# A change to a kernel

A Trainium2 kernel in Tile. Each change is traced through the code before it is run; then its result is given, and at the end why.

## The inputs

From the reference program:

~~~python
D_MODEL = 2048
BATCH = 1
SEQ = 256
DEPTH = 2
N_EVEN = (DEPTH + 1) // 2
N_ODD = DEPTH // 2
BLOCK = 128
ROPE_THETA = 10000.0
NORM_EPS = 1e-6
A_HEAD_DIM = 128
A_HEADS = D_MODEL // 2 // A_HEAD_DIM
A_WIDTH = A_HEADS * A_HEAD_DIM
A_PATTERNS = ((128, 1), (512, 4), (2048, 16))
B_WIDTH = D_MODEL // 2
B_BLOCKS = 8
B_BLOCK_DIM = B_WIDTH // B_BLOCKS
B_CONV = 4
LRU_C = 8.0
EVEN_IN = 3 * A_WIDTH + 2 * B_WIDTH
EVEN_MIX = A_WIDTH + B_WIDTH
C_HEAD_DIM = 64
C_HEADS = D_MODEL // 2 // C_HEAD_DIM
C_KV_HEADS = C_HEADS // 8
C_GROUP = C_HEADS // C_KV_HEADS
C_WIDTH = C_HEADS * C_HEAD_DIM
C_KV_WIDTH = C_KV_HEADS * C_HEAD_DIM
C_WINDOW = 128
D_WIDTH = D_MODEL // 2
D_GROUP_DIM = 16
D_GROUPS = D_WIDTH // D_GROUP_DIM
D_STATE = 64
ODD_IN = C_WIDTH + 2 * C_KV_WIDTH + D_WIDTH
ODD_MIX = C_WIDTH + D_WIDTH
D_FF = ((8 * D_MODEL // 3 + 127) // 128) * 128
FFN_CONV = 3
kernel_name = 'hybrid_dilated_lru_swa_s5_trunk'
F32 = jnp.float32
~~~

## The kernel

This version passes the check below. Parts that the changes do not touch are left out, as marked.

~~~python
import math
from contextlib import ExitStack
import numpy as np
import concourse.bass as bass
import concourse.tile as tile
from concourse import mybir
from concourse._compat import with_exitstack
F32 = mybir.dt.float32
F32R = mybir.dt.float32r
BF16 = mybir.dt.bfloat16
I32 = mybir.dt.int32
AF = mybir.ActivationFunctionType
ALU = mybir.AluOpType
PSUM = bass.MemoryType.PSUM
P = 128
D = 2048
T = 256
KT = D // P
EPS = 1e-6
NEG = -1.0e30
FLOOR = -3.0e38
DFF = 5504
FT = DFF // P
SEGS = (22, 21)
A_SCALE = 128.0 ** -0.5
C_SCALE = 64.0 ** -0.5
MAGIC = 12582912.0
# ... lines 28 to 32 left out
def split8(n):
    m = -(-n // 8)
    res, o = [], 0
    for j in range(m):
        c = n // m + (j < n % m)
        res.append((o, c))
        o += c
    return res
@with_exitstack
def trunk(ctx: ExitStack, tc: tile.TileContext, a: dict, out: bass.AP):
    nc = tc.nc
    V, S, G, PE, DMA = nc.vector, nc.scalar, nc.gpsimd, nc.tensor, nc.sync
    cst = ctx.enter_context(tc.tile_pool(name="cst", bufs=1))
    sb = ctx.enter_context(tc.tile_pool(name="sb", bufs=1))
    pp = ctx.enter_context(tc.tile_pool(name="pp", bufs=1, space=PSUM))
    uid = [0]
    def nm(s):
        uid[0] += 1
        return f"{s}_{uid[0]}"
    def t1(shape=(P, T), dtype=F32):
        return sb.tile(list(shape), dtype, tag="t1", name=nm("t1"), bufs=16)
    def t2(shape=(P, 512), dtype=F32):
        return sb.tile(list(shape), dtype, tag="t2", name=nm("t2"), bufs=48)
    def sm(shape=(P, 128), dtype=F32):
        return sb.tile(list(shape), dtype, tag="sm", name=nm("sm"), bufs=6)
    def act_tile():
        return t2((P, 2, T), F32R)
    def f32_tiles():
        t = t2((P, 2, T))
        return [t[:, 0, :], t[:, 1, :]]
    def psm():
        return pp.tile([P, 2, T], F32, tag="mm", name=nm("mm"), bufs=2)
    def pss():
        return pp.tile([P, 512], F32, tag="sp", name=nm("sp"), bufs=4)
    def psx():
        return pp.tile([P, 512], F32, tag="sx", name=nm("sx"), bufs=2)
    def const(name, shape, dtype=F32, src=None):
        t = cst.tile(list(shape), dtype, name="c_" + name)
        DMA.dma_start(t, a[name] if src is None else src)
        return t
    def mm(o, l, r, start, stop, **kw):
        PE.matmul(o, l, r, start=start, stop=stop, skip_group_check=True, **kw)
    x = [cst.tile([P, T], F32, name=f"x{i}") for i in range(KT)]
    cond = cst.tile([P, D], F32, name="cond")
    DMA.dma_start(cond, a["c"].to_broadcast([P, D]))
    ada_b = [const(f"ada_b{l}", (P, 96)) for l in range(2)]
    for i in range(KT):
        DMA.dma_start(x[i], a["xT"][:, i, :])
    norm_g = const("norm_g", (P, 5, KT))
    ident = const("ident", (P, P))
    inv = const("inv", (P, 2))
# ... lines 84 to 90 left out
    def load_positions():
        posi = t1(dtype=I32)
        DMA.dma_start(posi, a["positions"].to_broadcast([P, T]))
        return posi
    posi = load_positions()
    ones = cst.tile([P, P], F32, name="ones")
    V.memset(ones, 1.0)
    epsb = cst.tile([P, 1], F32, name="epsb")
    V.memset(epsb, EPS)
    neg1 = cst.tile([P, 1], F32, name="neg1")
# ... lines 101 to 105 left out
        V.scalar_tensor_tensor(th, th, 1.0, cs, op0=ALU.add, op1=ALU.mult)
        V.tensor_scalar_mul(cs, th, 0.5)
    mods = [cst.tile([P, 96], F32, name=f"mods{l}") for l in range(2)]
    def ada_tile(l, j):
        w = sb.tile([P, D], F32, tag="w", name=nm("ada"), bufs=3)
        DMA.dma_start(w, a["adaT"][l, j])
        V.tensor_tensor_reduce(out=w, in0=w, in1=cond, scale=1.0, scalar=0.0, op0=ALU.mult,
                               op1=ALU.add, accum_out=mods[l][:, j:j + 1])
    ada_left = []
    for l, q in ((0, 2), (0, 4), (0, 3), (0, 5), (1, 1), (1, 0), (1, 2), (1, 4), (1, 3), (1, 5)):
        ada_left += [(l, q * KT + i) for i in range(KT)]
    ada_done = [0]
    ada_quota = [0.0]
    def ada_fill(n):
        ada_quota[0] += n
        while ada_quota[0] >= 1.0 and ada_done[0] < len(ada_left):
            ada_quota[0] -= 1.0
            ada_tile(*ada_left[ada_done[0]])
            ada_done[0] += 1
    def ada_upto(n):
        while ada_done[0] < n:
            ada_tile(*ada_left[ada_done[0]])
            ada_done[0] += 1
    def bias_mods(l, q):
        m = mods[l][:, q * KT:(q + 1) * KT]
        V.tensor_tensor(m, m, ada_b[l][:, q * KT:(q + 1) * KT], op=ALU.add)
        return m
    def norm_affine(l, q, g):
        sh = bias_mods(l, q)
        sc = bias_mods(l, q + 1)
        A = cst.tile([P, KT], F32, name=nm("A"))
        V.scalar_tensor_tensor(A, sc, 1.0, norm_g[:, g, :], op0=ALU.add, op1=ALU.mult)
        return A, sh
    def rms():
        acc = t1()
        for i in range(KT):
            if i == 0:
                S.activation(acc, x[i], AF.Square)
            else:
                sq = t1()
                S.activation(sq, x[i], AF.Square)
                V.tensor_tensor(acc, acc, sq, op=ALU.add)
        ps = pss()
        mm(ps[:, :T], ones, acc, True, True)
        rt = t1()
        S.activation(rt, ps[:, :T], AF.Sqrt, bias=epsb, scale=1.0 / D)
        r = t1()
        V.reciprocal(r, rt)
        return r
    def modulated(A, sh):
        r = rms()
        return [modulated_tile(i, r, A, sh) for i in range(KT)]
    def modulated_tile(i, r, A, sh):
        t = t1()
        V.scalar_tensor_tensor(t, x[i], A[:, i:i + 1], r, op0=ALU.mult, op1=ALU.mult)
        o = act_tile()
        S.activation(o[:, 0, :], t, AF.Identity, bias=sh[:, i:i + 1])
        V.scalar_tensor_tensor(o[:, 1, :], t, sh[:, i:i + 1], o[:, 0, :].bitcast(F32),
                               op0=ALU.add, op1=ALU.subtract)
        return o
    def split_to(o, src):
        S.copy(o[:, 0, :], src)
        V.tensor_tensor(o[:, 1, :], src, o[:, 0, :].bitcast(F32), op=ALU.subtract)
    def pieces(src, n):
        w = sb.tile([P, D], F32, tag="w", name=nm("w"), bufs=3)
        DMA.dma_start(w[:, :n], src[:, :n])
        res = []
        for o in range(0, n, 1024):
            m = min(1024, n - o)
            hi = sb.tile([P, 1024], F32R, tag="hi", name=nm("hi"), bufs=4)
            lo = sb.tile([P, 1024], F32R, tag="lo", name=nm("lo"), bufs=4)
            S.copy(hi[:, :m], w[:, o:o + m])
            V.tensor_tensor(lo[:, :m], w[:, o:o + m], hi[:, :m].bitcast(F32), op=ALU.subtract)
            res.append((hi, lo))
        return res
    def group(srcs, acts):
        ps = psm()
        k, nk = 0, sum(n for _, n in srcs)
        for src, n in srcs:
            pc = pieces(src, n * 256)
            for kk in range(n):
                hi, lo = pc[kk // 4]
                xa = acts[k]
                for m in range(2):
                    c = slice((kk % 4) * 256 + m * P, (kk % 4) * 256 + m * P + P)
                    mm(ps[:, m, :], hi[:, c], xa[:, 0, :], k == 0 and m == 0, False)
                    mm(ps[:, m, :], hi[:, c], xa[:, 1, :], False, False)
                    mm(ps[:, m, :], lo[:, c], xa[:, 0, :], False, k == nk - 1)
                k += 1
        return ps
    def group_f32(src, acts):
        ps = psm()
        nk = len(acts)
        w = sb.tile([P, D], F32, tag="w", name=nm("w"), bufs=3)
        DMA.dma_start(w[:, :nk * T], src[:, :nk * T])
        for k in range(nk):
            for m in range(2):
                mm(ps[:, m, :], w[:, k * T + m * P:k * T + m * P + P], acts[k], k == 0 and m == 0, k == nk - 1)
        return ps
    def slab(src, n, xa, first, last, pv, pg):
        w = sb.tile([P, D], F32, tag="w", name=nm("w"), bufs=3)
        DMA.dma_start(w[:, :n], src)
        hl = []
        for o in range(0, n, 1024):
            c = min(1024, n - o)
            hi = sb.tile([P, 1024], F32R, tag="hi", name=nm("hi"), bufs=4)
            lo = sb.tile([P, 1024], F32R, tag="lo", name=nm("lo"), bufs=4)
            S.copy(hi[:, :c], w[:, o:o + c])
            V.tensor_tensor(lo[:, :c], w[:, o:o + c], hi[:, :c].bitcast(F32), op=ALU.subtract)
            hl.append((hi, lo))
        for i, o in enumerate(pv):
            hi, lo = hl[0]
            cs, bs = slice((i // 2) * 512, (i // 2) * 512 + 512), slice((i % 2) * P, (i % 2) * P + P)
            mm(o, xa[:, 0, bs], hi[:, cs], first, False)
            mm(o, xa[:, 1, bs], hi[:, cs], False, False)
            mm(o, xa[:, 0, bs], lo[:, cs], False, last)
        for i, o in enumerate(pg):
            c = i * T + (1024 if pv else 0)
            hi, lo = hl[c // 1024]
            for m in range(2):
                cs = slice(c % 1024 + m * P, c % 1024 + m * P + P)
                mm(o[:, m, :], hi[:, cs], xa[:, 0, :], first and m == 0, False)
                mm(o[:, m, :], hi[:, cs], xa[:, 1, :], False, False)
                mm(o[:, m, :], lo[:, cs], xa[:, 0, :], False, last)
    def out_proj(name, g0, gate, acts, quota, chunked=False):
        f32 = acts[0].dtype == F32
        sp = split8(len(acts))
        for g in range(8):
            srcs = [(a[name][g0 + g * len(sp) + i], n) for i, (_, n) in enumerate(sp)]
            ps = group_f32(srcs[0][0], acts) if f32 else group(srcs, acts)
            for m in range(2):
                i = 2 * g + m
                xi, pi = x[i], ps[:, m, :]
                if chunked:
                    xi, pi = xi.rearrange("p (c j) -> p j c", j=4), pi.rearrange("p (j c) -> p j c", j=4)
                V.scalar_tensor_tensor(xi, pi, gate[:, i:i + 1], xi, op0=ALU.mult, op1=ALU.add)
            ada_fill(quota)
        return g0 + 8 * len(sp)
    def reduce_2pi(ang, tmp):
        V.tensor_scalar(tmp, ang, 1.0 / (2 * math.pi), MAGIC, op0=ALU.mult, op1=ALU.add)
        V.tensor_scalar_sub(tmp, tmp, MAGIC)
        for c in (C1, C2, C3):
            V.scalar_tensor_tensor(ang, tmp, -c, ang, op0=ALU.mult, op1=ALU.add)
    def sin_cos1(sn, cm, ang):
        S.activation(sn, ang, AF.Sin)
        S.activation(cm, ang, AF.Sin, scale=0.5)
        V.scalar_tensor_tensor(cm, cm, -2.0, cm, op0=ALU.mult, op1=ALU.mult)
    r0 = rms()
    A0, sh0 = cst.tile([P, KT], F32, name="A0"), mods[0][:, 0:KT]
    b1 = cst.tile([P, KT], F32, name="b1")
    V.tensor_scalar_add(b1, ada_b[0][:, KT:2 * KT], 1.0)
    def banks():
        return [p.rearrange("p a t -> p (a t)") for p in (psm(), psm())] + [pss() for _ in range(4)] + [psx()]
    ada_first = [(k, q) for k in range(KT) for q in (1, 0)]
    ready = [0]
    def ada_start(n):
        while ready[0] < min(n, 2 * KT):
            k, q = ada_first[ready[0]]
            c = slice(k, k + 1)
            ada_tile(0, q * KT + k)
            if q == 1:
                V.scalar_tensor_tensor(A0[:, c], mods[0][:, KT + k:KT + k + 1], b1[:, c], norm_g[:, 0, c],
                                       op0=ALU.add, op1=ALU.mult)
            else:
                V.tensor_tensor(sh0[:, c], sh0[:, c], ada_b[0][:, c], op=ALU.add)
                h.append(modulated_tile(k, r0, A0, sh0))
            ready[0] += 1
    h = []
    slabs = (("ev_a", 1792, 4, 3), ("ev_b", 1792, 0, 7), ("ev_c", 1536, 0, 6))
    part = []
    for si, (name, n, nv, ng) in enumerate(slabs):
        p = banks()[:nv + ng]
        for k in range(8):
            ada_start(2 * k + 2 if si == 0 else 16 + (8 * (si - 1) + k + 1) * 10 // 16)
            slab(a[name][k], n, h[k], k == 0, k == 7, p[:nv], [b.rearrange("p (a t) -> p a t", a=2) for b in p[nv:]])
        for b in p:
            o = t2()
            S.copy(o, b)
            part.append(o)
    def slab_rest(si):
        name, n, nv, ng = slabs[si]
        p = banks()[:nv + ng]
        for k in range(8, KT):
            ada_start(2 * k + 2)
            slab(a[name][k], n, h[k], k == 8, k == 15, p[:nv], [b.rearrange("p (a t) -> p a t", a=2) for b in p[nv:]])
        res = part[7 * si:7 * si + nv + ng]
        for o, b in zip(res, p):
            V.tensor_tensor(o, b, o, op=ALU.add)
        return res[:nv], [o.rearrange("p (a t) -> p a t", a=2) for o in res[nv:]]
    def rope_tables(i, posi):
        ang, tmp = t1(), t1()
        V.tensor_copy(ang, posi)
        V.tensor_scalar_mul(ang, ang, inv[:, i:i + 1])
        reduce_2pi(ang, tmp)
        sn = cst.tile([P, T], F32, tag="sin", name=f"sin{i}")
        cs = cst.tile([P, T], F32, tag="cos", name=f"cos{i}")
        sin_cos1(sn, cs, ang)
        V.tensor_scalar_add(cs, cs, 1.0)
        V.tensor_scalar_mul(sn, sn, sgn[:, i:i + 1])
        return cs, sn
    def rope(o, src, tab, half):
        cs, sn = tab
        sw = t1()
        for b in range(0, P, 2 * half):
            S.copy(sw[b:b + half, :], src[b + half:b + 2 * half, :])
            S.copy(sw[b + half:b + 2 * half, :], src[b:b + half, :])
        V.tensor_tensor(sw, sw, sn, op=ALU.mult)
        V.tensor_tensor(o, src, cs, op=ALU.mult)
        V.tensor_tensor(o, o, sw, op=ALU.add)
    rope_a = rope_tables(0, posi)
    lam = lru_p[:, 7, :]
    sp2 = cst.tile([P, 8], F32, name="sp2")
    e, q, s1, s2 = (cst.tile([P, 8], F32, name=nm("sp")) for _ in range(4))
    V.tensor_scalar_mul(q, lam, -1.0)
    V.tensor_tensor(e, lam, q, op=ALU.max)
# ... lines 321 to 323 left out
    V.tensor_tensor(s1, e, s2, op=ALU.mult)
    V.tensor_tensor(s2, s1, s1, op=ALU.mult)
    V.tensor_scalar(e, s2, 1.0 / 17, 1.0 / 15, op0=ALU.mult, op1=ALU.add)
    for d in (13, 11, 9, 7, 5, 3, 1):
        V.tensor_tensor(e, e, s2, op=ALU.mult)
        V.tensor_scalar_add(e, e, 1.0 / d)
    V.tensor_tensor(e, e, s1, op=ALU.mult)
    V.tensor_scalar_max(q, q, 0.0)
    V.tensor_scalar_mul(q, q, 0.5)
    V.tensor_tensor(e, e, q, op=ALU.add)
    V.tensor_scalar_mul(sp2, e, 4.0)
    gb2 = cst.tile([P, 2, 8], F32, name="gb2")
    V.tensor_scalar_mul(gb2, lru_p[:, 5:7, :], 0.5)
    s5w = prepare_s5(nc, a, dict(s5c, t1=t1, t2=t2, sm=sm, cst=cst, reduce_2pi=reduce_2pi,
                                 sin_cos1=sin_cos1, nm=nm, ident=ident))
    dp = ctx.enter_context(tc.tile_pool(name="dp", bufs=1, space=bass.MemoryType.DRAM))
    s5d = [[dp.tile([P, 512], F32, name=f"s5_{i}_{j}") for j in range(6)] for i in range(8)]
    for i in range(8):
        DMA.dma_start(s5d[i][5], s5_turn(nc, s5w, i))
    def scores(ps, q, k):
        mm(ps[:, 0:P], q[:, 0:P], k[:, 0:P], True, True)
        mm(ps[:, P:384], q[:, P:T], k[:, 0:T], True, True)
    def masked_max(s, mx, ps, mask):
        for b, c in ((0, slice(0, P)), (1, slice(P, 384))):
            V.tensor_tensor_reduce(out=s[:, c], in0=ps[:, c], in1=mask[:, c], scale=1.0, scalar=FLOOR,
                                   op0=ALU.add, op1=ALU.max, accum_out=mx[:, b:b + 1])
    def weights_T(s, rd):
        for b, c in ((0, slice(0, P)), (1, slice(P, 384))):
            V.tensor_scalar_mul(s[:, c], s[:, c], rd[:, b:b + 1])
        tp = pss()
        for j in range(3):
            PE.transpose(tp[:, j * P:(j + 1) * P], s[:, j * P:(j + 1) * P], ident)
        pt = t2((P, 384))
        S.copy(pt, tp[:, :384])
        return pt
    def attend(o, pt, v0, v1):
        mm(o[:, 0:P], v0, pt[:, 0:P], True, True)
        mm(o[:, P:T], v0, pt[:, P:T], True, False)
        mm(o[:, P:T], v1, pt[:, T:384], False, True)
    def attn_a1(q, k):
        ps = pss()
        scores(ps, q, k)
        s = t2((P, 384))
        st = sm((P, 8))
        masked_max(s, st[:, 0:2], ps, mask_a)
        V.tensor_scalar_mul(st[:, 2:4], st[:, 0:2], -A_SCALE)
        for b, c in ((0, slice(0, P)), (1, slice(P, 384))):
            S.activation(s[:, c], s[:, c], AF.Exp, bias=st[:, 2 + b:3 + b], scale=A_SCALE)
            V.tensor_tensor_reduce(out=s[:, c], in0=s[:, c], in1=mult_a[:, c], scale=1.0, scalar=0.0,
# ... lines 373 to 375 left out
    def attn_a2(h, s, rd, v, o):
        pt = weights_T(s, rd)
        po = pss()
        attend(po, pt, *(v[2 * (h // 4) + b][:, (h % 4) * P:(h % 4 + 1) * P] for b in range(2)))
        S.copy(o, po[:, :T])
    def roped(src):
        r = []
        for m in range(2):
            o = t1()
            rope(o, src[:, m, :], rope_a, 64)
            r.append(o)
        return r
    mix = []
    def heads(j, q, k):
        q, k = roped(q), roped(k)
        mix.extend(f32_tiles())
        w = [attn_a1(q[m], k[m]) for m in range(2)]
        for m in range(2):
            attn_a2(2 * j + m, *w[m], v, mix[2 * j + m])
    def lru1(i, x2, xin):
        bx, tt, aa = x2
# ... lines 397 to 402 left out
        DMA.dma_start(gw, a["gates"][i])
        pgt = psx()
        mm(pgt[:, 0:T], gw[:, 0, :], xc, True, True)
        mm(pgt[:, T:2 * T], gw[:, 1, :], xc, True, True)
        th, ti, r1 = t1(), t1(), t1()
        S.activation(th, pgt[:, 0:T], AF.Tanh, bias=gb2[:, 0, i:i + 1], scale=0.5)
        S.activation(tt, th, AF.Tanh, bias=sp2[:, i:i + 1], scale=sp2[:, i:i + 1])
        S.activation(ti, pgt[:, T:2 * T], AF.Tanh, bias=gb2[:, 1, i:i + 1], scale=0.5)
        V.scalar_tensor_tensor(bx, ti, 1.0, xc, op0=ALU.add, op1=ALU.mult)
        S.activation(r1, tt, AF.Identity, bias=1.0)
        V.reciprocal(r1, r1)
        V.tensor_tensor(bx, bx, r1, op=ALU.mult)
# ... lines 415 to 417 left out
    _, (k1, q2, k2, q3, k3, yb0, xb0) = slab_rest(1)
# ... lines 419 to 421 left out
    _, (yb1, xb1, yb2, xb2, yb3, xb3) = slab_rest(2)
    for half, ys, xs in ((0, (yb0, yb1), (xb0, xb1)), (1, (yb2, yb3), (xb2, xb3))):
# ... lines 424 to 429 left out
        for g in range(2):
            S.activation(ys[g], ys[g], AF.Gelu_apprx_tanh)
        for g in range(2):
            mix += f32_tiles()
            V.tensor_tensor(bx[g], bx[g], tt[g], op=ALU.mult)
            for m in range(2):
                hs = t1()
                V.tensor_tensor_scan(hs, aa[g][:, m, :], bx[g][:, m, :], 0.0, op0=ALU.mult, op1=ALU.add)
                V.tensor_tensor(mix[8 + 4 * half + 2 * g + m], hs, ys[g][:, m, :], op=ALU.mult)
        ada_fill(8)
    ada_upto(16)
    gate = bias_mods(0, 2)
    g0 = out_proj("ev_out", 0, gate, mix[:8], 1.4)
    out_proj("ev_out", g0, gate, mix[8:], 1.4)
    def ffn(l, h, quota, gate_of, each):
        fp = cst.tile([P, 4, 2 * FT], F32, tag="ffn_p", name=f"ffn_p{l}")
        DMA.dma_start(fp, a[f"ffn_p{l}"])
        m0, g0, gate = 0, 0, None
        for seg in SEGS:
            gated = [act_tile() for _ in range(seg)]
            for m in range(m0, m0 + seg):
                ps = group([(a[f"ffn_in{l}"][2 * m + i], 8) for i in range(2)], h)
                cv = []
                for s in range(2):
                    c = t1()
                    j = s * FT + m
                    S.activation(c, ps[:, s, :], AF.Identity, bias=fp[:, 3, j:j + 1], scale=fp[:, 2, j:j + 1])
                    for d in (1, 2):
                        V.scalar_tensor_tensor(c[:, d:], ps[:, s, :T - d], fp[:, 2 - d, j:j + 1], c[:, d:],
                                               op0=ALU.mult, op1=ALU.add)
                    cv.append(c)
                S.activation(cv[0], cv[0], AF.Gelu_apprx_tanh)
                V.tensor_tensor(cv[0], cv[0], cv[1], op=ALU.mult)
                split_to(gated[m - m0], cv[0])
                ada_fill(quota)
                each(m)
            if gate is None:
                gate = gate_of()
            g0 = out_proj(f"ffn_out{l}", g0, gate, gated, quota)
            m0 += seg
    ada_upto(48)
    A, sh = norm_affine(0, 3, 1)
    h = modulated(A, sh)
    def gate0():
        ada_upto(64)
        return bias_mods(0, 5)
    def each(m):
        if m % 5 == 2 and m // 5 < 8:
            for d, t in zip(s5d[m // 5][:5], s5_tables(nc, s5w, m // 5, psx, mm)):
                DMA.dma_start(d, t)
    ffn(0, h, 0.95, gate0, each)
    ada_upto(96)
    A, sh = norm_affine(1, 0, 2)
    h = modulated(A, sh)
    sinks = cst.tile([P, 16], F32, name="sinks")
    DMA.dma_start(sinks, a["sinks"].to_broadcast([P, 16]))
    glb2 = const("glb", (P, 8))
    V.tensor_scalar_mul(glb2, glb2, 0.5)
    rope_c = rope_tables(1, load_positions())
    def od_group(g):
        return group([(a["od_in"][2 * g + i], 8) for i in range(2)], h)
    zs = []
    def s5(i):
        if i % 2 == 0:
            zs.extend(f32_tiles())
        tabs = [t2() for _ in range(6)]
        for d, t in zip(s5d[i], tabs):
            DMA.dma_start(t, d)
        s5_tile(nc, s5w, i, us[i], tabs, zs[i], psx, mm)
    mix = []
    ps = od_group(4)
    ks = t1()
    rope(ks, ps[:, 0, :], rope_c, 32)
    vT = t1()
    S.copy(vT, ps[:, 1, :])
    tp = pss()
    vt = []
    for b in range(2):
        PE.transpose(tp[:, b * P:(b + 1) * P], vT[:, b * P:(b + 1) * P], ident)
        o = t1()[:, :P]
        S.copy(o, tp[:, b * P:(b + 1) * P])
        vt.append(o)
    kd = []
    for j in range(2):
        k2 = t1()
        for b in range(2):
            S.copy(k2[b * 64:(b + 1) * 64, :], ks[j * 64:(j + 1) * 64, :])
        kd.append(k2)
    def attn_c1(hd, q):
        r = slice((hd % 2) * 64, (hd % 2) * 64 + 64)
        ps = pss()
        scores(ps, q[r], kd[hd // 8][r])
        s = t2((P, 384))
# ... lines 523 to 526 left out
        V.tensor_scalar_mul(st[:, 4:6], st[:, 2:4], -1.0)
        for b, c in ((0, slice(0, P)), (1, slice(P, 384))):
            S.activation(s[:, c], s[:, c], AF.Exp, bias=st[:, 4 + b:5 + b], scale=C_SCALE,
                         accum_out=st[:, 6 + b:7 + b])
        S.activation(st[:, 8:10], st[:, 4:6], AF.Exp, bias=sk)
        V.tensor_tensor(st[:, 6:8], st[:, 6:8], st[:, 8:10], op=ALU.add)
        V.reciprocal(st[:, 10:12], st[:, 6:8])
        return s, st[:, 10:12]
    def attn_c2(hd, s, rd, po):
        pt = weights_T(s, rd)
        vs = slice((hd // 8) * 64, (hd // 8) * 64 + 64)
        attend(po[(hd % 2) * 64:(hd % 2) * 64 + 64], pt, vt[0][:, vs], vt[1][:, vs])
    for g in range(4):
        ps = od_group(g)
        mix += f32_tiles()
        q = []
        for m in range(2):
            q.append(t1())
            rope(q[m], ps[:, m, :], rope_c, 32)
        w = {e: attn_c1(4 * g + e, q[e // 2]) for e in range(2)}
        for m in range(2):
            po = pss()
            for e in (2 * m, 2 * m + 1):
                if e + 2 < 4:
                    w[e + 2] = attn_c1(4 * g + e + 2, q[(e + 2) // 2])
                attn_c2(4 * g + e, *w[e], po)
            S.copy(mix[2 * g + m], po[:, :T])
        ada_fill(2.0)
    us = [t2((P, 2, 4, 64)) for _ in range(4)]
    us = [us[i // 2][:, i % 2] for i in range(8)]
    for g in range(4):
        ps = od_group(5 + g)
        for m in range(2):
            s5_load(nc, us[2 * g + m], ps[:, m, :])
            s5(2 * g + m)
        ada_fill(2.0)
    ada_upto(112)
    gate = bias_mods(1, 2)
    g0 = out_proj("od_out", 0, gate, mix[:8], 1.4)
    for i in range(8):
        S.activation(zs[i], zs[i], AF.Gelu_apprx_tanh)
    for g in range(4):
        ps = group_f32(a["glu"][g], zs)
        mix += f32_tiles()
        for m in range(2):
            i = 2 * g + m
            th = t1()
            S.activation(th, ps[:, m, :], AF.Tanh, bias=glb2[:, i:i + 1], scale=0.5)
            V.scalar_tensor_tensor(th, th, 1.0, zs[i], op0=ALU.add, op1=ALU.mult)
            S.activation(mix[8 + i], th, AF.Copy, scale=0.5)
    out_proj("od_out", g0, gate, mix[8:], 1.4, chunked=True)
    ada_upto(144)
    A, sh = norm_affine(1, 3, 3)
    h = modulated(A, sh)
    def gate1():
        ada_upto(160)
        return bias_mods(1, 5)
    ffn(1, h, 1.6, gate1, lambda m: None)
    r = rms()
    for i in range(KT):
        o = t1()
        V.scalar_tensor_tensor(o, x[i], norm_g[:, 4, i:i + 1], r, op0=ALU.mult, op1=ALU.mult)
        DMA.dma_start(out[:, i, :], o)
def cmul(V, o_re, o_im, ar, ai, br, bi, tmp):
    V.tensor_tensor(tmp, ai, bi, op=ALU.mult)
    V.tensor_tensor(o_re, ar, br, op=ALU.mult)
    V.tensor_tensor(o_re, o_re, tmp, op=ALU.subtract)
    V.tensor_tensor(tmp, ai, br, op=ALU.mult)
    V.tensor_tensor(o_im, ar, bi, op=ALU.mult)
    V.tensor_tensor(o_im, o_im, tmp, op=ALU.add)
def prepare_s5(nc, a, f):
    V, S = nc.vector, nc.scalar
    cst, sm = f["cst"], f["sm"]
    st = f["st"]
    lre, lim = st[:, 0, :], st[:, 1, :]
    new = lambda: sm((P, 32))
    src, dt, tmp, ti = st[:, 2, :], new(), new(), sm((P, 32), I32)
    V.tensor_scalar(tmp, src, 1.0 / math.log(2.0), MAGIC, op0=ALU.mult, op1=ALU.add)
    V.tensor_scalar_sub(tmp, tmp, MAGIC)
    V.tensor_scalar(tmp, tmp, -127.0, 128.0, op0=ALU.max, op1=ALU.min)
    V.scalar_tensor_tensor(dt, tmp, -LN2_HI, src, op0=ALU.mult, op1=ALU.add)
    V.scalar_tensor_tensor(dt, tmp, -LN2_LO, dt, op0=ALU.mult, op1=ALU.add)
    V.tensor_scalar(dt, dt, -1.0, 1.0, op0=ALU.max, op1=ALU.min)
    V.tensor_scalar(tmp, tmp, 127.0, 8388608.0, op0=ALU.add, op1=ALU.mult)
    V.tensor_copy(ti, tmp)
# ... lines 612 to 614 left out
    V.tensor_tensor(dt, dt, tmp, op=ALU.mult)
    V.tensor_scalar(dt, dt, 2.0, 1.0, op0=ALU.mult, op1=ALU.add)
    V.tensor_tensor(dt, dt, ti.bitcast(F32), op=ALU.mult)
    ak = cst.tile([P, 2, 4, 32], F32, name="s5_ak")
    a_re, a_im = ak[:, 0, 0, :], ak[:, 1, 0, :]
    em, ang, sn, cm = new(), new(), new(), new()
    V.tensor_tensor(em, lre, dt, op=ALU.mult)
    V.tensor_tensor(ang, lim, dt, op=ALU.mult)
# ... lines 623 to 625 left out
    V.scalar_tensor_tensor(em, em, 2.0, tmp, op0=ALU.mult, op1=ALU.mult)
    f["reduce_2pi"](ang, tmp)
    f["sin_cos1"](sn, cm, ang)
    r4 = cst.tile([P, 32], F32, name="s5_r4")
    phi = cst.tile([P, 32], F32, name="s5_phi")
    V.tensor_scalar_add(r4, em, 1.0)
    V.tensor_tensor(r4, r4, r4, op=ALU.mult)
    V.tensor_tensor(r4, r4, r4, op=ALU.mult)
    V.tensor_scalar_mul(phi, ang, 4.0)
    f["reduce_2pi"](phi, tmp)
    V.tensor_tensor(a_re, em, cm, op=ALU.mult)
    V.tensor_tensor(a_re, a_re, em, op=ALU.add)
    V.tensor_tensor(cm, a_re, cm, op=ALU.add)
    V.tensor_scalar_add(a_re, cm, 1.0)
    V.scalar_tensor_tensor(a_im, em, 1.0, sn, op0=ALU.add, op1=ALU.mult)
    fr, fi = dt, em
    V.tensor_tensor(tmp, lre, lre, op=ALU.mult)
    V.tensor_tensor(sn, lim, lim, op=ALU.mult)
    V.tensor_tensor(tmp, tmp, sn, op=ALU.add)
    V.reciprocal(tmp, tmp)
    V.tensor_tensor(fr, cm, lre, op=ALU.mult)
    V.tensor_tensor(sn, a_im, lim, op=ALU.mult)
    V.tensor_tensor(fr, fr, sn, op=ALU.add)
    V.tensor_tensor(fr, fr, tmp, op=ALU.mult)
    V.tensor_tensor(fi, a_im, lre, op=ALU.mult)
    V.tensor_tensor(sn, cm, lim, op=ALU.mult)
    V.tensor_tensor(fi, fi, sn, op=ALU.subtract)
    V.tensor_tensor(fi, fi, tmp, op=ALU.mult)
    fb = cst.tile([P, 2, 32], F32, name="s5_f")
# ... lines 655 to 661 left out
def s5_tables(nc, w, i, pss, mm):
    V, S, G, PE = nc.vector, nc.scalar, nc.gpsimd, nc.tensor
    t1, t2, sm, a, par, ident = (w[k] for k in ("t1", "t2", "sm", "a", "par", "ident"))
    ts = slice(4 * i, 4 * i + 4)
    def powers(k0, k1, x):
        n = k1 - k0 + 1
        s = [P, 4, n, 16]
        d = [t1((P, 4, 4, 16)) for _ in range(3)]
        ar, ai = (w["ak"][:, r, k0 - 1:k1, ts].rearrange("p k t -> p t k").unsqueeze(3).to_broadcast(s) for r in (0, 1))
        xr, xi = (v.unsqueeze(2).to_broadcast(s) for v in x)
        o = slice(4 - n, 4)
        cmul(V, d[0][:, :, o, :], d[1][:, :, o, :], ar, ai, xr, xi, d[2][:, :, o, :])
        return d
    craw = t1((P, 4, 4, 16))
    nc.sync.dma_start(craw, a["s5_cb"][i])
    d = powers(1, 4, (craw[:, 0], craw[:, 1]))
    c0 = t1((P, 2, 4, 2, 16))
    ckf = [t2() for _ in range(2)]
    ck = [v.rearrange("p (t k e c) -> p t k e c", t=4, k=4, e=2) for v in ckf]
    for r in range(2):
        for e in range(2):
            m = par[:, 1 + r, e:e + 1]
            S.activation(ck[r][:, :, :, e, :], d[r], AF.Copy, scale=m)
            S.activation(c0[:, r, :, e, :], craw[:, r], AF.Copy, scale=m)
    b0, tmp = [sm((P, 4, 16)) for _ in range(2)], sm((P, 4, 16))
    fr, fi = (w["f"][:, r, ts].unsqueeze(2).to_broadcast([P, 4, 16]) for r in (0, 1))
    cmul(V, b0[0], b0[1], fr, fi, craw[:, 2], craw[:, 3], tmp)
    d = powers(1, 3, b0)
    bT = [t2() for _ in range(2)]
    bk = []
    for r in range(2):
        S.copy(d[r][:, :, 0, :], b0[r])
        o = t2((P, 4, 4, 2, 16))
        for e in range(2):
            S.activation(o[:, :, :, e, :], d[r], AF.Copy, scale=par[:, 1, e:e + 1])
        tp = pss()
        for t in range(4):
            PE.transpose(tp[:, t * P:(t + 1) * P], o[:, t].rearrange("p k e c -> p (k e c)"), ident)
        S.copy(bT[r], tp)
        bk.append(o)
    dd = sm((P, 4, 32))
    V.tensor_tensor(dd, w["eye"].unsqueeze(1).to_broadcast([P, 4, 32]),
                    w["d"][:, ts].unsqueeze(2).to_broadcast([P, 4, 32]), op=ALU.mult)
    kps = pss().rearrange("p (t c) -> p t c", t=4)
    for t in range(4):
        mm(kps[:, t, 0:32], ident, dd[:, t, :], True, False)
        for r in range(2):
            mm(kps[:, t, 0:32], bk[r][:, t].rearrange("p k e c -> p (k e c)"),
               c0[:, r, t].rearrange("p e c -> p (e c)"), False, r == 1)
    kTf = t2()
    kT = kTf.rearrange("p (t j c) -> p t j c", t=4, j=4)
    G.memset(kTf, 0.0)
    for k in range(4):
        for q in range(k, 4):
            S.copy(kT[32 * q:32 * q + 32, :, k + 3 - q, :], kps[32 * k:32 * k + 32, :, 0:32])
    return *bT, *ckf, kTf
def s5_turn(nc, w, i):
    V, t1 = nc.vector, w["t1"]
    ts = slice(4 * i, 4 * i + 4)
    ang, tmp = t1((P, 4, 64)), t1((P, 4, 64))
    V.tensor_tensor(ang, w["phi"][:, ts].unsqueeze(2).to_broadcast([P, 4, 64]),
                    w["cnt"][:, 0, :].unsqueeze(1).to_broadcast([P, 4, 64]), op=ALU.mult)
    w["reduce_2pi"](ang, tmp)
    rotf = w["t2"]()
    rot = rotf.rearrange("p (r t c) -> p r t c", r=2, t=4)
    w["sin_cos1"](rot[:, 1], rot[:, 0], ang)
    V.tensor_scalar_add(rot[:, 0], rot[:, 0], 1.0)
    return rotf
def s5_load(nc, u, ups):
    un = ups.rearrange("p (c j) -> p j c", j=4)
    for t in range(4):
        for q in range(4):
            nc.scalar.copy(u[32 * q:32 * q + 32, t, :], un[32 * t:32 * t + 32, 3 - q, :])
def s5_tile(nc, w, i, u, tabs, z, pss, mm):
    V, S, G = nc.vector, nc.scalar, nc.gpsimd
    t1 = w["t1"]
    bT, ck = ([v.rearrange("p (t s) -> p t s", t=4) for v in tabs[j:j + 2]] for j in (0, 2))
    kT = tabs[4].rearrange("p (t s) -> p t s", t=4)
    rot = tabs[5].rearrange("p (r t c) -> p r t c", r=2, t=4)
    new = lambda: t1((P, 4, 64))
    dec = new()
    for t in range(4):
        S.activation(dec[:, t, :], w["cnt"][:, 1, :], AF.Copy, scale=w["r4"][:, 4 * i + t:4 * i + t + 1])
    vps = pss().rearrange("p (r t c) -> p r t c", r=2, t=4)
    for r in range(2):
        for t in range(4):
            mm(vps[:, r, t, :], bT[r][:, t, :], u[:, t, :], True, True)
    vr, vi = vps[:, 0], vps[:, 1]
    cs, sn = rot[:, 0], rot[:, 1]
    wr, wi, x1, x2 = new(), new(), new(), new()
    V.tensor_tensor(wr, vr, cs, op=ALU.mult)
    V.tensor_tensor(x1, vi, sn, op=ALU.mult)
    V.tensor_tensor(wr, wr, x1, op=ALU.add)
    V.tensor_tensor(wi, vi, cs, op=ALU.mult)
    V.tensor_tensor(x2, vr, sn, op=ALU.mult)
    V.tensor_tensor(wi, wi, x2, op=ALU.subtract)
    fl = lambda t: t.rearrange("p t c -> p (t c)")
    V.tensor_tensor_scan(fl(x1), fl(dec), fl(wr), 0.0, op0=ALU.mult, op1=ALU.add)
    V.tensor_tensor_scan(fl(x2), fl(dec), fl(wi), 0.0, op0=ALU.mult, op1=ALU.add)
    hs = w["t2"]((P, 2, 4, 64))
    V.memset(hs[:, :, :, 0:1], 0.0)
    n = 63
    V.tensor_tensor(wr[:, :, :n], x1[:, :, :n], cs[:, :, :n], op=ALU.mult)
    V.tensor_tensor(wi[:, :, :n], x2[:, :, :n], sn[:, :, :n], op=ALU.mult)
    V.tensor_tensor(hs[:, 0, :, 1:], wr[:, :, :n], wi[:, :, :n], op=ALU.subtract)
    V.tensor_tensor(x1[:, :, :n], x1[:, :, :n], sn[:, :, :n], op=ALU.mult)
    V.tensor_tensor(x2[:, :, :n], x2[:, :, :n], cs[:, :, :n], op=ALU.mult)
    V.tensor_tensor(hs[:, 1, :, 1:], x1[:, :, :n], x2[:, :, :n], op=ALU.add)
    yps = pss()[:, :T].rearrange("p (t c) -> p t c", t=4)
    for t in range(4):
        mm(yps[:, t, :], kT[:, t, :], u[:, t, :], True, False)
        for r in range(2):
            mm(yps[:, t, :], ck[r][:, t, :], hs[:, r, t, :], False, r == 1)
    z = z.rearrange("p (j c) -> p j c", j=4)
    for t in range(4):
        for j in range(4):
            S.copy(z[32 * t:32 * t + 32, j, :], yps[32 * j:32 * j + 32, t, :])
def _chunks(w, cols, ks):
    res = []
    for c in cols:
        for k0, n in ks:
            t = w[k0 * P:(k0 + n) * P, c].reshape(n, P, -1).transpose(1, 0, 2).reshape(P, -1)
            if t.shape[1] < 2048:
                t = np.concatenate([t, np.zeros((P, 2048 - t.shape[1]), t.dtype)], axis=1)
            res.append(t)
    return np.ascontiguousarray(np.stack(res))
def _run(n, step, off=0):
    return [slice(off + i * step, off + (i + 1) * step) for i in range(n)]
def _columns(v):
    return np.ascontiguousarray(v.reshape(-1, P).T)
def _layout(i):
    i = {k: np.asarray(v) for k, v in i.items()}
    r = {}
    r["c"] = i["c"].reshape(1, D)
    r["positions"] = i["positions"].reshape(1, T)
    r["xT"] = i["x"][0].T.reshape(KT, P, T).transpose(1, 0, 2)
    r["adaT"] = i["ada_w"].transpose(0, 2, 1).reshape(2, 96, P, D)
    r["norm_g"] = np.stack([_columns(v) for v in (i["norm_mix"][0], i["norm_ffn"][0], i["norm_mix"][1],
                                                  i["norm_ffn"][1], i["norm_final"])], axis=1)
    halves = [(0, 8), (8, 8)]
    w = i["ev_w_in"][0]
    q, k = _run(4, 256), _run(4, 256, 1024)
    xb, yb = _run(4, 256, 3072), _run(4, 256, 4096)
    for name, cols in (("ev_a", (slice(2048, 3072), q[0], k[0], q[1])),
                       ("ev_b", (k[1], q[2], k[2], q[3], k[3], yb[0], xb[0])),
                       ("ev_c", (yb[1], xb[1], yb[2], xb[2], yb[3], xb[3]))):
        r[name] = np.concatenate([w[:, c] for c in cols], axis=1).reshape(KT, P, -1)
    w = i["ev_w_out"][0]
    r["ev_out"] = np.concatenate([_chunks(w, _run(8, 256), [h]) for h in halves])
    w = i["od_w_in"][0]
    r["od_in"] = _chunks(w, _run(9, 256), halves)
    r["glu"] = _chunks(i["od_glu_w"][0], _run(4, 256), [(0, 8)])
    w = i["od_w_out"][0]
    r["od_out"] = np.concatenate([_chunks(w, _run(8, 256), [h]) for h in halves])
    for l in range(2):
        r[f"ada_b{l}"] = _columns(i["ada_b"][l])
        w = i["ffn_w_in"][l]
        cols = [np.r_[m * P:(m + 1) * P, DFF + m * P:DFF + (m + 1) * P] for m in range(FT)]
        r[f"ffn_in{l}"] = _chunks(w, cols, halves)
        w = i["ffn_w_out"][l]
        parts, k0 = [], 0
        for s in SEGS:
            parts.append(_chunks(w, _run(8, 256), [(k0 + o, n) for o, n in split8(s)]))
            k0 += s
        r[f"ffn_out{l}"] = np.concatenate(parts)
        r[f"ffn_p{l}"] = np.stack([_columns(v) for v in (*i["ffn_conv_w"][l], i["ffn_conv_b"][l])], axis=1)
    r["lru_p"] = np.stack([_columns(v) for v in (*i["ev_conv_w"][0], i["ev_conv_b"][0], i["ev_gate_a_b"][0],
                                                 i["ev_gate_x_b"][0], i["ev_lambda"][0])], axis=1)
    r["gates"] = np.stack([i["ev_gate_a_w"][0], i["ev_gate_x_w"][0]], axis=2)
    r["sinks"] = i["od_sinks"].reshape(1, 16)
    r["glb"] = _columns(i["od_glu_b"][0])
    def states(v):
        return v.reshape(32, P).T
    ld = np.repeat(i["od_log_dt"][0][:, None], 64, axis=1)
    r["s5_st"] = np.stack([states(v) for v in (i["od_a_re"][0], i["od_a_im"][0], ld)], axis=1)
    bc = [v.transpose(0, 2, 1) for v in (i["od_c_re"][0], i["od_c_im"][0])] + [i["od_b_re"][0], i["od_b_im"][0]]
    r["s5_cb"] = np.stack(bc).reshape(4, 8, 4, P, 16).transpose(1, 3, 0, 2, 4)
    r["s5_d"] = np.tile(i["od_d"][0].reshape(32, 32).T, (4, 1))
    row = np.arange(P)
# ... lines 841 to 847 left out
    r["inv"] = np.stack([np.tile(inv[0], 2), np.tile(inv[1], 4)], axis=1).astype(f32)
    r["sgn"] = np.stack([np.where(row % (2 * n) < n, -1.0, 1.0) for n in (64, 32)], axis=1).astype(f32)
    t, s = np.arange(T)[:, None], np.arange(T)[None, :]
    d = t - s
    times = ((d >= 0) & (d <= 128)).astype(f32) + ((d >= 0) & (d % 4 == 0)) + ((d >= 0) & (d % 16 == 0))
    near = (d >= 0) & (d <= 127)
    bf = mybir.dt.np(BF16) if hasattr(mybir.dt, "np") else __import__("ml_dtypes").bfloat16
    pack = lambda m: np.concatenate([m[:P, :P], m[P:, :]], axis=1)
    r["mult_a"] = pack(times).astype(bf)
    r["mask_a"] = pack(np.where(times > 0, 0.0, NEG)).astype(bf)
    r["mask_c"] = pack(np.where(near, 0.0, NEG)).astype(bf)
    return {k: np.ascontiguousarray(v) for k, v in r.items()}
def kernel(**inputs):
    import concourse.bacc as bacc
# ... lines 862 to 864 left out
    aps = {k: nc.dram_tensor("in_" + k, v.shape, mybir.dt.from_np(v.dtype), kind="ExternalInput").ap()
           for k, v in arrays.items()}
    o = nc.dram_tensor("out_x", (P, KT, T), F32, kind="ExternalOutput").ap()
# ... lines 868 to 870 left out
    got = r.results[0]["out_x"]
    return np.ascontiguousarray(got.transpose(1, 0, 2).reshape(D, T).T)[None]
~~~

## The check

Each version is built for the chip and then run in the instruction-level simulator with its race detector on. The run must end, and the outputs must be finite and agree with the reference within bounds. A version can fail by a data race, a semaphore race, a deadlock, NaN or inf, wrong values, a read of memory that it has not written, or a refusal by the build. The simulator fills memory that was never written with NaN and refuses most reads of bytes that still belong to an earlier tile. Tile gives a tile its slot at its first write; tiles of one tag take their slots in the order in which the code first writes them, while other ready work may be reordered; a deadlock over slots is found when the kernel is built.

## Change 1, to the kernel above

~~~diff
--- before.py
+++ after.py
@@ -112,8 +112,8 @@
         V.tensor_tensor_reduce(out=w, in0=w, in1=cond, scale=1.0, scalar=0.0, op0=ALU.mult,
                                op1=ALU.add, accum_out=mods[l][:, j:j + 1])
     ada_left = []
-    for l, q in ((0, 2), (0, 4), (0, 3), (0, 5), (1, 1), (1, 0), (1, 2), (1, 4), (1, 3), (1, 5)):
-        ada_left += [(l, q * KT + i) for i in range(KT)]
+    for l, qs in ((0, (1, 0)), (0, (2,)), (0, (4, 3)), (0, (5,)), (1, (1, 0)), (1, (2,)), (1, (4, 3)), (1, (5,))):
+        ada_left += [(l, q * KT + i) for i in range(KT) for q in qs]
     ada_done = [0]
     ada_quota = [0.0]
     def ada_fill(n):
@@ -130,12 +130,6 @@
         m = mods[l][:, q * KT:(q + 1) * KT]
         V.tensor_tensor(m, m, ada_b[l][:, q * KT:(q + 1) * KT], op=ALU.add)
         return m
-    def norm_affine(l, q, g):
-        sh = bias_mods(l, q)
-        sc = bias_mods(l, q + 1)
-        A = cst.tile([P, KT], F32, name=nm("A"))
-        V.scalar_tensor_tensor(A, sc, 1.0, norm_g[:, g, :], op0=ALU.add, op1=ALU.mult)
-        return A, sh
     def rms():
         acc = t1()
         for i in range(KT):
@@ -152,9 +146,6 @@
         r = t1()
         V.reciprocal(r, rt)
         return r
-    def modulated(A, sh):
-        r = rms()
-        return [modulated_tile(i, r, A, sh) for i in range(KT)]
     def modulated_tile(i, r, A, sh):
         t = t1()
         V.scalar_tensor_tensor(t, x[i], A[:, i:i + 1], r, op0=ALU.mult, op1=ALU.mult)
@@ -163,6 +154,19 @@
         V.scalar_tensor_tensor(o[:, 1, :], t, sh[:, i:i + 1], o[:, 0, :].bitcast(F32),
                                op0=ALU.add, op1=ALU.subtract)
         return o
+    def modulator(l, q, g):
+        r = rms()
+        A, b1 = cst.tile([P, KT], F32, tag="A", name=nm("A")), cst.tile([P, KT], F32, tag="b1", name=nm("b1"))
+        V.tensor_scalar_add(b1, ada_b[l][:, (q + 1) * KT:(q + 2) * KT], 1.0)
+        at = ada_left.index((l, (q + 1) * KT))
+        sc, sh, b0 = mods[l][:, (q + 1) * KT:], mods[l][:, q * KT:], ada_b[l][:, q * KT:]
+        def tile_of(i):
+            ada_upto(at + 2 * i + 2)
+            c = slice(i, i + 1)
+            V.scalar_tensor_tensor(A[:, c], sc[:, c], b1[:, c], norm_g[:, g, c], op0=ALU.add, op1=ALU.mult)
+            V.tensor_tensor(sh[:, c], sh[:, c], b0[:, c], op=ALU.add)
+            return modulated_tile(i, r, A, sh)
+        return tile_of
     def split_to(o, src):
         S.copy(o[:, 0, :], src)
         V.tensor_tensor(o[:, 1, :], src, o[:, 0, :].bitcast(F32), op=ALU.subtract)
@@ -250,34 +254,31 @@
         S.activation(sn, ang, AF.Sin)
         S.activation(cm, ang, AF.Sin, scale=0.5)
         V.scalar_tensor_tensor(cm, cm, -2.0, cm, op0=ALU.mult, op1=ALU.mult)
-    r0 = rms()
-    A0, sh0 = cst.tile([P, KT], F32, name="A0"), mods[0][:, 0:KT]
-    b1 = cst.tile([P, KT], F32, name="b1")
-    V.tensor_scalar_add(b1, ada_b[0][:, KT:2 * KT], 1.0)
-    def banks():
-        return [p.rearrange("p a t -> p (a t)") for p in (psm(), psm())] + [pss() for _ in range(4)] + [psx()]
-    ada_first = [(k, q) for k in range(KT) for q in (1, 0)]
-    ready = [0]
-    def ada_start(n):
-        while ready[0] < min(n, 2 * KT):
-            k, q = ada_first[ready[0]]
-            c = slice(k, k + 1)
-            ada_tile(0, q * KT + k)
-            if q == 1:
-                V.scalar_tensor_tensor(A0[:, c], mods[0][:, KT + k:KT + k + 1], b1[:, c], norm_g[:, 0, c],
-                                       op0=ALU.add, op1=ALU.mult)
-            else:
-                V.tensor_tensor(sh0[:, c], sh0[:, c], ada_b[0][:, c], op=ALU.add)
-                h.append(modulated_tile(k, r0, A0, sh0))
-            ready[0] += 1
+    def banks(n=7):
+        res = [p.rearrange("p a t -> p (a t)") for p in (psm(), psm())]
+        return res + [psx()] + [pss() for _ in range(n - 3)]
+    def pairs(p):
+        return [b.rearrange("p (a t) -> p a t", a=2) for b in p]
+    def slab_start(name, l, q, g, n, quota):
+        tile_of = modulator(l, q, g)
+        p, h = pairs(banks(n)), []
+        for k in range(KT):
+            h.append(tile_of(k))
+            slab(a[name][k], n * T, h[k], k == 0, k == KT - 1, (), p)
+            ada_fill(quota)
+        return h, p
+    tile_of = modulator(0, 0, 0)
     h = []
     slabs = (("ev_a", 1792, 4, 3), ("ev_b", 1792, 0, 7), ("ev_c", 1536, 0, 6))
     part = []
     for si, (name, n, nv, ng) in enumerate(slabs):
         p = banks()[:nv + ng]
         for k in range(8):
-            ada_start(2 * k + 2 if si == 0 else 16 + (8 * (si - 1) + k + 1) * 10 // 16)
-            slab(a[name][k], n, h[k], k == 0, k == 7, p[:nv], [b.rearrange("p (a t) -> p a t", a=2) for b in p[nv:]])
+            if si == 0:
+                h.append(tile_of(k))
+            else:
+                ada_fill(10.0 / 16)
+            slab(a[name][k], n, h[k], k == 0, k == 7, p[:nv], pairs(p[nv:]))
         for b in p:
             o = t2()
             S.copy(o, b)
@@ -286,12 +287,15 @@
         name, n, nv, ng = slabs[si]
         p = banks()[:nv + ng]
         for k in range(8, KT):
-            ada_start(2 * k + 2)
-            slab(a[name][k], n, h[k], k == 8, k == 15, p[:nv], [b.rearrange("p (a t) -> p a t", a=2) for b in p[nv:]])
+            if si == 0:
+                h.append(tile_of(k))
+            else:
+                ada_fill(0.7)
+            slab(a[name][k], n, h[k], k == 8, k == 15, p[:nv], pairs(p[nv:]))
         res = part[7 * si:7 * si + nv + ng]
         for o, b in zip(res, p):
             V.tensor_tensor(o, b, o, op=ALU.add)
-        return res[:nv], [o.rearrange("p (a t) -> p a t", a=2) for o in res[nv:]]
+        return res[:nv], pairs(res[nv:])
     def rope_tables(i, posi):
         ang, tmp = t1(), t1()
         V.tensor_copy(ang, posi)
@@ -436,19 +440,19 @@
                 hs = t1()
                 V.tensor_tensor_scan(hs, aa[g][:, m, :], bx[g][:, m, :], 0.0, op0=ALU.mult, op1=ALU.add)
                 V.tensor_tensor(mix[8 + 4 * half + 2 * g + m], hs, ys[g][:, m, :], op=ALU.mult)
-        ada_fill(8)
-    ada_upto(16)
+    ada_upto(48)
     gate = bias_mods(0, 2)
-    g0 = out_proj("ev_out", 0, gate, mix[:8], 1.4)
-    out_proj("ev_out", g0, gate, mix[8:], 1.4)
-    def ffn(l, h, quota, gate_of, each):
+    g0 = out_proj("ev_out", 0, gate, mix[:8], 1.2)
+    out_proj("ev_out", g0, gate, mix[8:], 1.2)
+    def ffn(l, quota, gate_of, each):
         fp = cst.tile([P, 4, 2 * FT], F32, tag="ffn_p", name=f"ffn_p{l}")
         DMA.dma_start(fp, a[f"ffn_p{l}"])
         m0, g0, gate = 0, 0, None
+        h, first = slab_start(f"ffn_first{l}", l, 3, 2 * l + 1, 7, 0.4 * quota)
         for seg in SEGS:
             gated = [act_tile() for _ in range(seg)]
             for m in range(m0, m0 + seg):
-                ps = group([(a[f"ffn_in{l}"][2 * m + i], 8) for i in range(2)], h)
+                ps = first[m] if m < 7 else group([(a[f"ffn_in{l}"][2 * (m - 7) + i], 8) for i in range(2)], h)
                 cv = []
                 for s in range(2):
                     c = t1()
@@ -461,33 +465,28 @@
                 S.activation(cv[0], cv[0], AF.Gelu_apprx_tanh)
                 V.tensor_tensor(cv[0], cv[0], cv[1], op=ALU.mult)
                 split_to(gated[m - m0], cv[0])
-                ada_fill(quota)
+                ada_fill(quota if m >= 7 else 0)
                 each(m)
             if gate is None:
                 gate = gate_of()
             g0 = out_proj(f"ffn_out{l}", g0, gate, gated, quota)
             m0 += seg
-    ada_upto(48)
-    A, sh = norm_affine(0, 3, 1)
-    h = modulated(A, sh)
     def gate0():
-        ada_upto(64)
+        ada_upto(96)
         return bias_mods(0, 5)
     def each(m):
-        if m % 5 == 2 and m // 5 < 8:
-            for d, t in zip(s5d[m // 5][:5], s5_tables(nc, s5w, m // 5, psx, mm)):
+        if m % 4 == 0 and 2 <= m // 4 < 10:
+            for d, t in zip(s5d[m // 4 - 2][:5], s5_tables(nc, s5w, m // 4 - 2, psx, mm)):
                 DMA.dma_start(d, t)
-    ffn(0, h, 0.95, gate0, each)
-    ada_upto(96)
-    A, sh = norm_affine(1, 0, 2)
-    h = modulated(A, sh)
+    ffn(0, 1.1, gate0, each)
+    h, first = slab_start("od_first", 1, 0, 2, 3, 0.2)
     sinks = cst.tile([P, 16], F32, name="sinks")
     DMA.dma_start(sinks, a["sinks"].to_broadcast([P, 16]))
     glb2 = const("glb", (P, 8))
     V.tensor_scalar_mul(glb2, glb2, 0.5)
     rope_c = rope_tables(1, load_positions())
     def od_group(g):
-        return group([(a["od_in"][2 * g + i], 8) for i in range(2)], h)
+        return first[g] if g < 3 else group([(a["od_in"][2 * (g - 3) + i], 8) for i in range(2)], h)
     zs = []
     def s5(i):
         if i % 2 == 0:
@@ -497,7 +496,7 @@
             DMA.dma_start(t, d)
         s5_tile(nc, s5w, i, us[i], tabs, zs[i], psx, mm)
     mix = []
-    ps = od_group(4)
+    ps = od_group(0)
     ks = t1()
     rope(ks, ps[:, 0, :], rope_c, 32)
     vT = t1()
@@ -537,7 +536,7 @@
         vs = slice((hd // 8) * 64, (hd // 8) * 64 + 64)
         attend(po[(hd % 2) * 64:(hd % 2) * 64 + 64], pt, vt[0][:, vs], vt[1][:, vs])
     for g in range(4):
-        ps = od_group(g)
+        ps = od_group(1 + g)
         mix += f32_tiles()
         q = []
         for m in range(2):
@@ -560,9 +559,9 @@
             s5_load(nc, us[2 * g + m], ps[:, m, :])
             s5(2 * g + m)
         ada_fill(2.0)
-    ada_upto(112)
+    ada_upto(144)
     gate = bias_mods(1, 2)
-    g0 = out_proj("od_out", 0, gate, mix[:8], 1.4)
+    g0 = out_proj("od_out", 0, gate, mix[:8], 1.2)
     for i in range(8):
         S.activation(zs[i], zs[i], AF.Gelu_apprx_tanh)
     for g in range(4):
@@ -575,13 +574,10 @@
             V.scalar_tensor_tensor(th, th, 1.0, zs[i], op0=ALU.add, op1=ALU.mult)
             S.activation(mix[8 + i], th, AF.Copy, scale=0.5)
     out_proj("od_out", g0, gate, mix[8:], 1.4, chunked=True)
-    ada_upto(144)
-    A, sh = norm_affine(1, 3, 3)
-    h = modulated(A, sh)
     def gate1():
-        ada_upto(160)
+        ada_upto(192)
         return bias_mods(1, 5)
-    ffn(1, h, 1.6, gate1, lambda m: None)
+    ffn(1, 1.6, gate1, lambda m: None)
     r = rms()
     for i in range(KT):
         o = t1()
@@ -785,6 +781,8 @@
                 t = np.concatenate([t, np.zeros((P, 2048 - t.shape[1]), t.dtype)], axis=1)
             res.append(t)
     return np.ascontiguousarray(np.stack(res))
+def _rows(w, cols):
+    return np.ascontiguousarray(np.concatenate([w[:, c] for c in cols], axis=1).reshape(-1, P, sum(w[:1, c].size for c in cols)))
 def _run(n, step, off=0):
     return [slice(off + i * step, off + (i + 1) * step) for i in range(n)]
 def _columns(v):
@@ -805,11 +803,13 @@
     for name, cols in (("ev_a", (slice(2048, 3072), q[0], k[0], q[1])),
                        ("ev_b", (k[1], q[2], k[2], q[3], k[3], yb[0], xb[0])),
                        ("ev_c", (yb[1], xb[1], yb[2], xb[2], yb[3], xb[3]))):
-        r[name] = np.concatenate([w[:, c] for c in cols], axis=1).reshape(KT, P, -1)
+        r[name] = _rows(w, cols)
     w = i["ev_w_out"][0]
     r["ev_out"] = np.concatenate([_chunks(w, _run(8, 256), [h]) for h in halves])
     w = i["od_w_in"][0]
-    r["od_in"] = _chunks(w, _run(9, 256), halves)
+    cols = [_run(9, 256)[g] for g in (4, 0, 1, 2, 3, 5, 6, 7, 8)]
+    r["od_first"] = _rows(w, cols[:3])
+    r["od_in"] = _chunks(w, cols[3:], halves)
     r["glu"] = _chunks(i["od_glu_w"][0], _run(4, 256), [(0, 8)])
     w = i["od_w_out"][0]
     r["od_out"] = np.concatenate([_chunks(w, _run(8, 256), [h]) for h in halves])
@@ -817,7 +817,8 @@
         r[f"ada_b{l}"] = _columns(i["ada_b"][l])
         w = i["ffn_w_in"][l]
         cols = [np.r_[m * P:(m + 1) * P, DFF + m * P:DFF + (m + 1) * P] for m in range(FT)]
-        r[f"ffn_in{l}"] = _chunks(w, cols, halves)
+        r[f"ffn_first{l}"] = _rows(w, cols[:7])
+        r[f"ffn_in{l}"] = _chunks(w, cols[7:], halves)
         w = i["ffn_w_out"][l]
         parts, k0 = [], 0
         for s in SEGS:
~~~

### Trace

1. The hunks, in order.
- `ada_left`: now 192 entries, scale and shift columns interleaved; SBUF `mods`, tag `w`.
- `norm_affine` and `modulated` are removed.
- `modulator` is new: `cst` tags `A` and `b1` (one slot each), `r` in `t1`, `pss` through `rms`.
- `banks(n)`: order mm, mm, sx, sp…; `pairs` and `slab_start` are new; `ada_start` gives way to `tile_of`.
- `slab_rest`: appends `h[8..15]` for `si == 0`.
- `ada_upto` targets 48, 96, 144, 192; quotas change.
- `ffn`: seven groups come from `first`, index `2 * (m - 7) + i`; `each` fires at other `m`; tags `t2`, `sx`.
- Odd layer: three groups come from `first`; `od_group` is renumbered.
- `_layout`: `_rows`, `od_first`, `ffn_first{l}`, shortened `od_in` and `ffn_in{l}`.

2. Is every `mods` column written before it is read? The new list by position:
- 0–31: layer 0, q 1/0; 32–47: q 2; 48–79: q 4/3; 80–95: q 5.
- 96–127: layer 1, q 1/0; 128–143: q 2; 144–175: q 4/3; 176–191: q 5.

The gates follow `ada_upto(48)`, `(96)`, `(144)`, `(192)`, each the end of its block. `at = ada_left.index((l, (q + 1) * KT))` gives 0, 48, 96, 144. For `ffn(0)`: `tile_of(0)` runs up to 50, entries (0,64) and (0,48); `tile_of(7)` up to 64, ending with (0,71), (0,55); `tile_of(15)` up to 80, ending with (0,79), (0,63). `sc = mods[0][:, 64:]` and `sh = mods[0][:, 48:]` with `c = slice(i, i + 1)` read those columns. `ada_done` only rises, so no column is rewritten after `V.tensor_tensor(sh[:, c], sh[:, c], b0[:, c], ...)` adds its bias once. `ada_fill` stops at `len(ada_left)`. The quotas shift timing only.

3. Values and operands of `modulator`. `A[:, c] = (sc + b1) * norm_g[:, g, c]` with `b1 = ada_b + 1`, which is the old `(sc + ada_b + 1) * g` with one fp32 sum regrouped. `g` is 0, `2 * l + 1` = 1 and 3, and 2, matching the `norm_g` stack in `_layout`. All operands are fp32 SBUF starting at partition 0 on VectorE. `rms()` is traced after the preceding `out_proj` writes of `x`. `tile_of` reads only locals of `modulator`, so the later rebinding of `q` and `g` in `trunk` does not reach it. The removed functions held no explicit waits; the ordering comes from tile accesses, and each write is traced before its read.

4. Can the single slots of `A` and `b1` block? The first pair is last read in `slab_rest(0)` at `k = 15`. The second `b1` is written inside `ffn(0)`, later in program order. Each later pair is finished inside its own `slab_start`. One slot per tag is enough.

5. PSUM slots in the even layer: mm 2, sp 4, sx 2, eight banks. `ev_a`: `pv` = mm, mm, sx, sp and `pg` = three sp, each 512 fp32 wide. `ev_b` takes all seven. `ev_c` takes `banks()[:6]`: mm, mm, sx, three sp; the fourth `pss()` tile is never written and so never takes a slot. `rms`'s sp tile is released by its `Sqrt` before the slab needs four. `S.copy(o, b)` or `V.tensor_tensor(o, b, o, ...)` frees every bank at the end of a slab. `pgt` in `lru1` is read by its two PSUM `Tanh` lines and is free again before the next slab. Lines 415–429 are partly left out.

6. `slab_start` in `ffn`, `n = 7`, width 1792. `pv = ()` makes `c = i * T`: 0 for i = 0, 768 for i = 3 (`hl[0]`), 1024 for i = 4, 1536 for i = 6 (`hl[1]`, columns 512–767 of the 768 written). Two `hi` and two `lo` tiles are live of four, and one `w` of three; `ada_tile` frees its own `w`.

Do the two groups in one bank clash? `first and m == 0` starts only the first matmul. The Trainium skill, "PSUM — Partial Sum Buffer", states that this clears the written-bits of the whole bank, so a later group on disjoint columns overwrites at its first matmul. `m = 1` covers columns 256–511 and then accumulates through k = 15.

7. Who frees those seven banks? Trips m = 0..6 read `first[m]` with `S.activation` and `V.scalar_tensor_tensor`, each with one PSUM tensor input, and request no PSUM. Trip m = 7 calls `psm()`, free since m = 0, and reads chunks 0 and 1; m = 42 reads chunks 70 and 71 of 36 × 2 = 72. `_rows(w, cols[:7])` has shape (16, 128, 1792), value and gate halves adjacent as `o[:, m, :]` expects. The two reading engines share one tile, and Tile orders them.

8. `each(m)` fires at m = 8, 12, …, 36 with index 0..7, so all eight `s5d[i][:5]` are written before `s5(i)` reads them. At m = 8 both sx slots are free, `first[2]` having been read at m = 2. Does `t2` overflow? The worst trip is m = 20: 16 `h`, 21 `gated`, and `ckf`, `bT`, `bk` at two each make 43; with `kTf` counted, 44 of 48. The old worst, m = 17, was three lower. Four slots remain; lines 655–661 of `prepare_s5` are left out. In the even layer `h` holds 8 tiles beside the 20 of `part`, and reaches 16 in `slab_rest(0)`: 36.

9. Odd layer. `banks(3)` is mm, mm, sx; width 768, a single `hl` entry, `c` = 0, 256, 512. The column order is (4, 0, 1, 2, 3, 5, 6, 7, 8):
- `od_group(0)` is old group 4, keys and values.
- `od_group(1)` and `(2)` are old 0 and 1.
- `od_group(3)` reads chunks 0, 1, old group 2; `(4)` is old 3.
- `od_group(5)` reads chunks 4, 5, old 5; `(8)` reads 10, 11 of 12.

While `first[1]` and `first[2]` are held, attention requests only `pss()`, and all four sp slots are free. `od_group(3)` needs mm after both were read; `s5_tile` needs sx after g = 1 read `first[2]`. No request precedes the release that it needs.

10. Space. `cst` loses `A0`, `b1` and three `A` tiles and gains two of 64 bytes per partition; other tags keep their sizes and counts. `r` holds one `t1` slot of 16 through each slab, alongside one `t`.

11. Weighing. No index, shape or first-read fault turned up, and program order is feasible for every tag, with first writes kept in that order. The riskiest new access is holding seven PSUM banks across the `ffn` start. It is closed by `2 <= m // 4`, which keeps `s5_tables` away until m = 8, and by `first[m] if m < 7`, whose trips request no bank. Next comes the `t2` count of 44 of 48. The remaining uncertainty lies in the omitted lines. The forecast is a pass.

Verdict before the run: it passes the check (chance of passing: 77 in 100).

### Result

The version passed the check.

## Why change 1 passed

A near version deadlocked:

~~~text
DeadlockException: Deadlock detected!
Tile sp_1974_14411 (needed by I-14412, InstMatmult from kernel.py::506) is waiting for a slot of tag 'sp' of pool 'pp' (bufs=4); all of that tag's slots are held by sp_1843_13404, sp_1844_13405, sp_1845_13406, sp_1846_13407.
Tile mm_2203_15628 (needed by I-15639, InstMatmult from kernel.py::74) is waiting for a slot of tag 'mm' of pool 'pp' (bufs=2); all of that tag's slots are held by mm_1842_13403, mm_2161_15322.
Tile ada_2254_16007 (needed by I-16008, InstDMACopy from kernel.py::111) is waiting for a slot of tag 'w' of pool 'sb' (bufs=3); all of that tag's slots are held by w_2246_15936, w_2249_15960, w_2253_15987.
[cut]
~~~

From that version to this one (the hunks that bear on the fault; 2 others are left out):

~~~diff
--- before.py
+++ after.py
@@ -255,14 +255,15 @@
         S.activation(cm, ang, AF.Sin, scale=0.5)
         V.scalar_tensor_tensor(cm, cm, -2.0, cm, op0=ALU.mult, op1=ALU.mult)
-    def banks():
-        return [p.rearrange("p a t -> p (a t)") for p in (psm(), psm())] + [pss() for _ in range(4)] + [psx()]
+    def banks(n=7):
+        res = [p.rearrange("p a t -> p (a t)") for p in (psm(), psm())]
+        return res + [psx()] + [pss() for _ in range(n - 3)]
     def pairs(p):
         return [b.rearrange("p (a t) -> p a t", a=2) for b in p]
-    def slab_start(name, l, q, g, quota):
+    def slab_start(name, l, q, g, n, quota):
         tile_of = modulator(l, q, g)
-        p, h = pairs(banks()), []
+        p, h = pairs(banks(n)), []
         for k in range(KT):
             h.append(tile_of(k))
-            slab(a[name][k], 1792, h[k], k == 0, k == KT - 1, (), p)
+            slab(a[name][k], n * T, h[k], k == 0, k == KT - 1, (), p)
             ada_fill(quota)
         return h, p
@@ -479,5 +480,5 @@
                 DMA.dma_start(d, t)
     ffn(0, 1.1, gate0, each)
-    h, first = slab_start("od_first", 1, 0, 2, 0.5)
+    h, first = slab_start("od_first", 1, 0, 2, 3, 0.2)
     sinks = cst.tile([P, 16], F32, name="sinks")
     DMA.dma_start(sinks, a["sinks"].to_broadcast([P, 16]))
@@ -486,5 +487,5 @@
     rope_c = rope_tables(1, load_positions())
     def od_group(g):
-        return first[g] if g < 7 else group([(a["od_in"][2 * (g - 7) + i], 8) for i in range(2)], h)
+        return first[g] if g < 3 else group([(a["od_in"][2 * (g - 3) + i], 8) for i in range(2)], h)
     zs = []
     def s5(i):
~~~

The weakest place is the start of the odd layer, where PSUM tiles from `slab_start` stay held while attention runs. The rule comes from the stated check, the code and the message: `sp` has four slots, and tiles of one tag are first written in code order.

In the near version `banks()` gave mm, mm, four sp, sx, and `od_first` held all seven. The message matches: mm_1842_13403, then sp_1843_13404 to sp_1846_13407, which are `first[1]` to `first[5]`. The waiting sp_1974_14411 is `tp = pss()`: counted from the line numbers of the printed hunks, `kernel.py::506` is the `PE.transpose` of `vT` that writes it. The sp holders are freed only by `rope` and `s5_load`, traced later. The `rope` calls write `t1` tiles that must follow `o = t1()[:, :P]`, which is copied from `tp`. `s5_load` writes `us`, `t2` tiles that must follow the `pt` tiles copied from later sp tiles. That closes the cycle, and the `t1` order explains why mm_1842_13403 is still held. The `mm` and `w` waits likely follow from it. The build found this deadlock, so no program existed.

`tp = pss()` stands unchanged in the passing version. It is protected by `slab_start("od_first", 1, 0, 2, 3, 0.2)` and `res + [psx()] + [pss() for _ in range(n - 3)]`: three banks, mm, mm, sx, and no sp. `first[g] if g < 3` matches that count. Three banks in the old order: not run. The simulator pass settles nothing about the chip.

The trace in hindsight. Step 9 decided it: `banks(3)` leaves all four sp slots free. Step 11 ranked the `ffn` start as riskiest, but the near deadlock lies in the odd layer.

Step 3 has one false phrase, "reads only locals of `modulator`": `tile_of` also reads `norm_g` and calls `ada_upto` and `modulated_tile` from `trunk`. `q` and `g` are parameters, so the conclusion stands. The counts hold on recount: 192 entries, chunks 70 and 71 of 72, `t2` at 44 of 48.

Steps 4, 5 and 8 rested on left-out lines (the `slab_rest(0)` call, `lru1`, `prepare_s5`). Step 9 rested on the partly omitted `attn_c1` without saying so. The pass settles these doubts and the `t2` margin for this check.

To carry over. When a change keeps several PSUM accumulators live for later readers, list their tags and check that every tile requested before those reads still finds a free slot of its tag. Include transposes and other scratch tiles in that list.
